# A change to a kernel

A Trainium2 kernel in Tile. Each change is traced through the code before it is run; then its result is given, and at the end why.

## The reference

~~~python
import jax, jax.numpy as jnp
from jax import lax
import numpy as np
D_MODEL = 1024
BATCH = 1
SEQ = 1024
DEPTH = 1
CHUNK = 64
MIX_WIDTH = D_MODEL
POOL_WIDTH = MIX_WIDTH // 2
POOL_WINDOWS = (2, 4, 8, 16)
POOL_GROUPS = len(POOL_WINDOWS)
POOL_GROUP_DIM = POOL_WIDTH // POOL_GROUPS
HGRN_WIDTH = MIX_WIDTH - POOL_WIDTH
HGRN_EXPAND = 128
HGRN_HEADS = HGRN_WIDTH // HGRN_EXPAND
HGRN_DK = HGRN_EXPAND
HGRN_DV = HGRN_WIDTH // HGRN_HEADS
IN_COLS = POOL_WIDTH + 4 * HGRN_WIDTH
D_FF = 2816
CONV_WIDTH = 3
LN_EPS = 1e-5
RMS_EPS = 1e-6
ALPHA = (2.0 * DEPTH) ** 0.25
BETA = (8.0 * DEPTH) ** -0.25
kernel_name = "hymba_pool_hgrn2_deepnorm_block"
def layer_norm(x, g, b):
    xf = x.astype(jnp.float32)
    mu = jnp.mean(xf, axis=-1, keepdims=True)
    var = jnp.mean(jnp.square(xf - mu), axis=-1, keepdims=True)
    y = (xf - mu) * lax.rsqrt(var + LN_EPS)
    return (y * g + b).astype(x.dtype)
def pool_mixer(xp, pool_w, pool_scale):
    B, T, _ = xp.shape
    xf = xp.astype(jnp.float32)
    cs0 = jnp.pad(jnp.cumsum(xf, axis=1), ((0, 0), (1, 0), (0, 0)))
    pos = jnp.arange(1, T + 1, dtype=jnp.float32)
    outs = []
    for gi, w in enumerate(POOL_WINDOWS):
        sl = slice(gi * POOL_GROUP_DIM, (gi + 1) * POOL_GROUP_DIM)
        c = cs0[..., sl]
        lagged = jnp.pad(c, ((0, 0), (w - 1, 0), (0, 0)))[:, :T]
        mean = (c[:, 1:] - lagged) / jnp.minimum(pos, float(w))[None, :, None]
        d = (mean - xf[..., sl]).astype(xp.dtype)
        outs.append(jnp.einsum('btc,cd->btd', d, pool_w[gi]))
    return jnp.concatenate(outs, axis=-1) * pool_scale
def hgrn2_mixer(q, f_pre, i, g, lb, gnorm_w):
    B, T, _ = q.shape
    nC = T // CHUNK
    H = HGRN_HEADS
    lbf = lb.astype(jnp.float32)
    forget = lbf + (1.0 - lbf) * jax.nn.sigmoid(f_pre.astype(jnp.float32))
    log_f = jnp.log(forget)
    k = 1.0 - forget
    qf = jax.nn.silu(q.astype(jnp.float32))
    def to_chunks(t, d):
        return t.astype(jnp.float32).reshape(B, nC, CHUNK, H, d).transpose(1, 0, 3, 2, 4)
    qh, lfh, kh = to_chunks(qf, HGRN_DK), to_chunks(log_f, HGRN_DK), to_chunks(k, HGRN_DK)
    vh = to_chunks(i, HGRN_DV)
    causal = jnp.tril(jnp.ones((CHUNK, CHUNK), dtype=bool))
    def step(S, inp):
        qc, lfc, kc, vc = inp
        b = jnp.cumsum(lfc, axis=2)
        diff = b[:, :, :, None, :] - b[:, :, None, :, :]
        decay = jnp.exp(jnp.where(causal[:, :, None], diff, -jnp.inf))
        scores = jnp.einsum('bhtd,bhsd,bhtsd->bhts', qc, kc, decay)
        o = jnp.einsum('bhts,bhse->bhte', scores, vc) \
            + jnp.einsum('bhtd,bhde->bhte', qc * jnp.exp(b), S)
        b_last = b[:, :, -1:, :]
        S = jnp.exp(b_last)[:, :, 0, :, None] * S \
            + jnp.einsum('bhsd,bhse->bhde', kc * jnp.exp(b_last - b), vc)
        return S, o
    S0 = jnp.zeros((B, H, HGRN_DK, HGRN_DV), jnp.float32)
    _, o = lax.scan(step, S0, (qh, lfh, kh, vh))
    o = o.transpose(1, 0, 3, 2, 4).reshape(B, T, H, HGRN_DV)
    o = o * lax.rsqrt(jnp.mean(jnp.square(o), axis=-1, keepdims=True) + RMS_EPS) * gnorm_w
    o = o * jax.nn.silu(g.astype(jnp.float32).reshape(B, T, H, HGRN_DV))
    return o.reshape(B, T, HGRN_WIDTH).astype(q.dtype)
def conv_gated_mlp(h, w_up, conv_w, conv_b, w_down):
    u = jnp.einsum('btd,df->btf', h, w_up)
    T = u.shape[1]
    up = jnp.pad(u, ((0, 0), (CONV_WIDTH - 1, 0), (0, 0)))
    uc = conv_b + sum(conv_w[j] * up[:, j:j + T] for j in range(CONV_WIDTH))
    a, v = jnp.split(uc, 2, axis=-1)
    return jnp.einsum('btf,fd->btd', jax.nn.gelu(a) * v, w_down)
def setup_inputs(seed: int = 0) -> dict:
    key = jax.random.key(seed)
    ks = jax.random.split(key, 16)
    n = jax.random.normal
    f32 = jnp.float32
    return {
        "x": n(ks[0], (BATCH, SEQ, D_MODEL), f32),
        "w_in": n(ks[1], (DEPTH, D_MODEL, IN_COLS), f32) * D_MODEL ** -0.5,
        "pool_w": n(ks[2], (DEPTH, POOL_GROUPS, POOL_GROUP_DIM, POOL_GROUP_DIM), f32) * POOL_GROUP_DIM ** -0.5,
        "pool_scale": 1.0 + 0.02 * n(ks[3], (DEPTH, POOL_WIDTH), f32),
        "hgrn_lb": n(ks[4], (DEPTH + 1, HGRN_WIDTH), f32),
        "hgrn_gnorm": 1.0 + 0.02 * n(ks[5], (DEPTH, HGRN_DV), f32),
        "w_out": n(ks[6], (DEPTH, MIX_WIDTH, D_MODEL), f32) * (MIX_WIDTH ** -0.5 * BETA),
        "ln1_g": 1.0 + 0.02 * n(ks[7], (DEPTH, D_MODEL), f32),
        "ln1_b": 0.02 * n(ks[8], (DEPTH, D_MODEL), f32),
        "w_up": n(ks[9], (DEPTH, D_MODEL, 2 * D_FF), f32) * D_MODEL ** -0.5,
        "conv_w": n(ks[10], (DEPTH, CONV_WIDTH, 2 * D_FF), f32) * CONV_WIDTH ** -0.5,
        "conv_b": 0.02 * n(ks[11], (DEPTH, 2 * D_FF), f32),
        "w_down": n(ks[12], (DEPTH, D_FF, D_MODEL), f32) * (D_FF ** -0.5 * BETA),
        "ln2_g": 1.0 + 0.02 * n(ks[13], (DEPTH, D_MODEL), f32),
        "ln2_b": 0.02 * n(ks[14], (DEPTH, D_MODEL), f32),
    }
def reference(x, w_in, pool_w, pool_scale, hgrn_lb, hgrn_gnorm, w_out, ln1_g, ln1_b,
              w_up, conv_w, conv_b, w_down, ln2_g, ln2_b):
    lb_all = jnp.cumsum(jax.nn.softmax(hgrn_lb.astype(jnp.float32), axis=0), axis=0)
    splits = [POOL_WIDTH, POOL_WIDTH + HGRN_WIDTH, POOL_WIDTH + 2 * HGRN_WIDTH,
              POOL_WIDTH + 3 * HGRN_WIDTH]
    h = x
    for l in range(DEPTH):
        proj = jnp.einsum('btd,dc->btc', h, w_in[l])
        xp, q, f_pre, i, g = jnp.split(proj, splits, axis=-1)
        y_a = pool_mixer(xp, pool_w[l], pool_scale[l])
        y_b = hgrn2_mixer(q, f_pre, i, g, lb_all[l], hgrn_gnorm[l])
        mix = jnp.einsum('btc,cd->btd', jnp.concatenate([y_a, y_b], axis=-1), w_out[l])
        h = layer_norm(ALPHA * h + mix, ln1_g[l], ln1_b[l])
        ffn = conv_gated_mlp(h, w_up[l], conv_w[l], conv_b[l], w_down[l])
        h = layer_norm(ALPHA * h + ffn, ln2_g[l], ln2_b[l])
    return h
_first_inputs = setup_inputs
def setup_inputs(seed=0):
    import zlib
    import numpy as np
    out = dict(_first_inputs(seed))
    spreads = {}
    factors = {'pool_scale': 8.0,
     'hgrn_lb': 2.865,
     'hgrn_gnorm': 8.0,
     'ln1_g': 2.728,
     'ln1_b': 2.846,
     'conv_b': 6.511,
     'ln2_g': 2.739,
     'ln2_b': 2.874}
    for name, (base, spread) in spreads.items():
        noise = np.random.default_rng([zlib.crc32(name.encode()), seed]).standard_normal(out[name].shape)
        drawn = base * np.exp(spread * noise) if base else spread * noise
        out[name] = __import__('jax').numpy.asarray(drawn.astype(out[name].dtype))
    for name, factor in factors.items():
        out[name] = (out[name] * factor).astype(out[name].dtype)
    return out
_narrow_inputs = setup_inputs
def setup_inputs(seed=0):
    out = dict(_narrow_inputs(seed))
    wider = {'pool_scale': 3.52, 'hgrn_gnorm': 4.19, 'ln2_g': 3.08, 'ln2_b': 3.08}
    for name, times in wider.items():
        mean = out[name].mean()
        out[name] = (mean + times * (out[name] - mean)).astype(out[name].dtype)
    return out
_drawn_inputs = setup_inputs
def setup_inputs(seed=0):
    import zlib
    import numpy as np
    out = dict(_drawn_inputs(seed))
    spreads = {}
    factors = {}
    for name, (base, spread) in spreads.items():
        noise = np.random.default_rng([zlib.crc32(name.encode()), seed]).standard_normal(out[name].shape)
        drawn = base * np.exp(spread * noise) if base else spread * noise
        out[name] = __import__('jax').numpy.asarray(drawn.astype(out[name].dtype))
    for name, factor in factors.items():
        out[name] = (out[name] * factor).astype(out[name].dtype)
    return out
~~~

## The kernel

This version passes the check below.

~~~python
from contextlib import ExitStack
import numpy as np
import concourse.bass as bass
import concourse.tile as tile
from concourse import mybir
from concourse._compat import with_exitstack
F32 = mybir.dt.float32
F32R = mybir.dt.float32r
U8 = mybir.dt.uint8
AF = mybir.ActivationFunctionType
ALU = mybir.AluOpType
AX = mybir.AxisListType
P = 128
T = 1024
D = 1024
KT = D // P
NH = 4
CW = 512
NC = T // P
NL = 7
DFF = 2816
NF = DFF // P
GRP = (2,) * 9 + (4,)
ALPHA = 2.0 ** 0.25
LN_EPS = 1e-5
RMS_EPS = 1e-6
PK_LB, PK_PS, PK_CW, PK_CB, PK_IC = 0, 8, 12, 12 + 6 * NF, 12 + 8 * NF
PK_GN = PK_IC + 64
PK_N = PK_GN + 1
SCRATCH = 1024
LEVEL_GAP = 4.0
@with_exitstack
def block_kernel(ctx: ExitStack, tc: tile.TileContext, x, xT, w_ct, w_i, pool_w, w_out, w_up, w_down, pk, rows, masks, ident, out):
    nc = tc.nc
    V, A, G, PE = nc.vector, nc.scalar, nc.gpsimd, nc.tensor
    const = ctx.enter_context(tc.tile_pool(name="const", bufs=1))
    lnp = ctx.enter_context(tc.tile_pool(name="lnp", bufs=1))
    small = ctx.enter_context(tc.tile_pool(name="small", bufs=4))
    rawp = ctx.enter_context(tc.tile_pool(name="rawp", bufs=3))
    big = ctx.enter_context(tc.tile_pool(name="big", bufs=1))
    wp = ctx.enter_context(tc.tile_pool(name="wp", bufs=5))
    ps = ctx.enter_context(tc.tile_pool(name="ps", bufs=4, space=bass.MemoryType.PSUM))
    def unit():
        return ps.tile([P, 1024], F32, tag="u", name="u")
    def raw(src, pieces=1):
        r = rawp.tile([P, 1024], F32, tag="raw", name="raw")
        c = 1024 // pieces
        for i in range(pieces):
            nc.sync.dma_start(out=r[:, i * c:(i + 1) * c], in_=src[:, i * c:(i + 1) * c])
        return r
    def split(r, h, l):
        A.activation(out=h, in_=r, func=AF.Copy)
        V.tensor_tensor(out=l, in0=r, in1=h.bitcast(F32), op=ALU.subtract)
    def wpair():
        return wp.tile([P, 1024], F32R, tag="wh", name="wh"), wp.tile([P, 1024], F32R, tag="wl", name="wl")
    def weight(src, pieces=1):
        r = raw(src, pieces)
        h, l = wpair()
        c = 1024 // pieces
        for i in range(pieces):
            s = slice(i * c, (i + 1) * c)
            split(r[:, s], h[:, s], l[:, s])
        return h, l
    halves = [slice(0, 512), slice(512, 1024)]
    def mm3(o, ah, al, bh, bl, start, stop):
        PE.matmul(o, lhsT=ah, rhs=bh, start=start, stop=False)
        PE.matmul(o, lhsT=ah, rhs=bl, start=False, stop=False)
        PE.matmul(o, lhsT=al, rhs=bh, start=False, stop=stop)
    clock = [0.0]
    sides = []
    def tick(us):
        clock[0] += us
    def side(gen):
        sides.append([clock[0], gen])
    def pump(drain=False):
        while True:
            due = [s for s in sides if drain or s[0] <= clock[0]]
            if not due:
                return
            s = min(due, key=lambda e: e[0])
            try:
                s[0] = max(s[0], clock[0]) + next(s[1])
            except StopIteration:
                sides.remove(s)
    pkt = const.tile([P, PK_N], F32, name="pkt")
    identt = const.tile([P, P], F32, name="identt")
    onest = const.tile([P, P], F32R, name="onest")
    maskt = const.tile([P, NL, 512], U8, name="maskt")
    lbt = const.tile([P, 2, NH], F32, name="lbt")
    epst = const.tile([P, 2], F32, name="epst")
    bh = big.tile([P, KT, T], F32R, name="bh")
    bl = big.tile([P, KT, T], F32R, name="bl")
    def load_x(k, pieces):
        r = rawp.tile([P, 1024], F32, tag="raw", name="rawx")
        c = 1024 // pieces
        for i in range(pieces):
            s = slice(i * c, (i + 1) * c)
            nc.sync.dma_start(out=r[:, s], in_=xT[k, :, s])
            split(r[:, s], bh[:, k, s], bl[:, k, s])
    hgp = tc.tile_pool(name="hgp", bufs=1)
    hg = hgp.__enter__()
    sets = [[hg.tile([P, 1024], F32, name=f"hg{i}_{j}") for j in range(5)] for i in range(2)]
    yo = [hg.tile([P, 1024], F32, name=f"yo{j}") for j in range(NH)]
    vt = [hg.tile([P, 2, CW], F32, name=f"vt{j}") for j in range(4)]
    def proj_c(u, w, k, n):
        ns = slice(n * 512, (n + 1) * 512)
        ks = slice(k * P, (k + 1) * P)
        mm3(u[:, ns], w[0][:, ks], w[1][:, ks], bh[:, k, ns], bl[:, k, ns], k == 0, k == KT - 1)
    def proj_tile(w, k_outer=False):
        u = unit()
        kn = [(k, n) for k in range(KT) for n in range(2)] if k_outer else [(k, n) for n in range(2) for k in range(KT)]
        for k, n in kn:
            proj_c(u, w, k, n)
            tick(0.65)
            pump()
        return u
    def proj_i(ws):
        for tp in range(4):
            u = unit()
            for hf in range(2):
                ts = slice((2 * tp + hf) * P, (2 * tp + hf + 1) * P)
                o = u[:, hf * 512:(hf + 1) * 512]
                for k in range(KT):
                    ks = slice((k % 2) * 512, (k % 2 + 1) * 512)
                    wh, wl = ws[k // 2]
                    mm3(o, bh[:, k, ts], bl[:, k, ts], wh[:, ks], wl[:, ks], k == 0, k == KT - 1)
                    tick(0.65)
                    pump()
            A.activation(out=vt[tp], in_=u.rearrange("p (a b) -> p a b", a=2), func=AF.Copy)
            done.add(("v", tp))
    done = set()
    def col(c):
        return c // 2 * P + c % 2 * 512
    def vchunk(c, hs):
        j = c // 2 + c % 2 * 4
        return vt[j // 2][:, j % 2, hs]
    def view(t, off, *dims):
        return bass.AP(tensor=t.tensor, offset=off, ap=[[1024, P], *dims])
    def natural(ap, e):
        v = ap.rearrange("p (q e t) -> p q e t", e=2, t=P)[:, :, e, :]
        return v[:, :, ::-1] if e else v
    def stored(ap, e):
        return ap[:, e * 512:(e + 1) * 512].rearrange("p (q t) -> p q t", t=P)
    def column_sums(v):
        h, l = wpair()
        split(v, h, l)
        yield 2.5
        u = unit()
        for n in range(2):
            PE.matmul(u[:, halves[n]], lhsT=onest, rhs=h[:, halves[n]], start=True, stop=False)
            PE.matmul(u[:, halves[n]], lhsT=onest, rhs=l[:, halves[n]], start=False, stop=True)
        tick(0.9)
        return u
    def hgrn_head(h, uf, uq):
        F, K, Q, QF, sc = sets[h % 2]
        A.activation(out=F, in_=uf, func=AF.Sigmoid)
        V.tensor_scalar(out=F, in0=F, scalar1=lbt[:, 1, h:h + 1], scalar2=lbt[:, 0, h:h + 1], op0=ALU.mult, op1=ALU.add)
        V.tensor_scalar(out=K, in0=F, scalar1=-1.0, scalar2=1.0, op0=ALU.mult, op1=ALU.add)
        A.activation(out=Q, in_=uq, func=AF.Sigmoid)
        V.tensor_tensor(out=Q, in0=uq, in1=Q, op=ALU.mult)
        V.tensor_tensor(out=QF, in0=Q, in1=F, op=ALU.mult)
        V.tensor_tensor(out=Q, in0=Q, in1=K, op=ALU.mult)
        G.memset(sc, 0.0)
        yield 5.0
        ud = yield from column_sums(Q)
        V.copy_predicated(out=sc.rearrange("p (o c) -> p o c", o=2),
                          mask=maskt[:, 0:1, :].broadcast_to([P, 2, 512]),
                          data=ud.rearrange("p (o c) -> p o c", o=2))
        for lv in range(NL):
            hh = 1 << lv
            nb = 256 // hh
            def first(t, run=1, n=None):
                return view(t, 0, [512 + hh, 2], [2 * hh, nb], [run, n or hh])
            def second(t, run=1, n=None):
                return view(t, hh, [512 - hh, 2], [2 * hh, nb], [run, n or hh])
            km = Q[:, halves[lv % 2]]
            A.activation(out=km.rearrange("p (b o t) -> p o b t", o=2, t=hh), in_=first(K), func=AF.Copy)
            yield 0.8
            ul = unit()
            for p in range(4):
                PE.matmul(ul[:, p * P:(p + 1) * P], lhsT=km[:, p * P:(p + 1) * P],
                          rhs=view(QF, p * P + hh, [2 * hh, 64 // hh], [512 - hh, 2], [1, hh]), start=True, stop=True)
            tick(0.9)
            V.tensor_tensor(out=first(K), in0=first(K), in1=second(F, 0), op=ALU.mult)
            V.tensor_tensor(out=second(QF), in0=second(QF), in1=first(F, 0), op=ALU.mult)
            o_t = "p (b o t) -> p o b t"
            V.copy_predicated(out=second(sc), mask=maskt[:, lv, :].rearrange(o_t, o=2, t=hh), data=ul[:, :512].rearrange(o_t, o=2, t=hh))
            V.tensor_tensor(out=view(F, 0, [512, 2], [2 * hh, nb]), in0=first(F, 1, 1).squeeze(3), in1=second(F, 1, 1).squeeze(3), op=ALU.mult)
            yield LEVEL_GAP
        while ("v", 3) not in done:
            yield 1.0
        hs = slice(h * P, (h + 1) * P)
        ut = unit()
        for c in range(NC - 1):
            PE.transpose(out=ut[:, c * P:(c + 1) * P], in_=K[:, col(c):col(c) + P], identity=identt)
        tick(1.0)
        KTr = Q
        A.activation(out=KTr[:, :7 * P], in_=ut[:, :7 * P], func=AF.Copy)
        yield 2.5
        up = unit()
        for c in range(NC - 1):
            PE.matmul(up[:, c * P:(c + 1) * P], lhsT=KTr[:, c * P:(c + 1) * P], rhs=vchunk(c, hs), start=True, stop=True)
        tick(1.5)
        S = K
        V.tensor_copy(out=S[:, 0:P], in_=up[:, 0:P])
        for c in range(1, NC - 1):
            cs = slice(c * P, (c + 1) * P)
            V.scalar_tensor_tensor(out=S[:, cs], in0=S[:, (c - 1) * P:c * P], scalar=F[:, col(c):col(c) + 1], in1=up[:, cs], op0=ALU.mult, op1=ALU.add)
        yield 4.0
        uo = unit()
        for c in range(NC):
            cs = slice(col(c), col(c) + P)
            PE.matmul(uo[:, cs], lhsT=vchunk(c, hs), rhs=sc[:, cs], start=True, stop=c == 0)
            if c:
                PE.matmul(uo[:, cs], lhsT=S[:, (c - 1) * P:c * P], rhs=QF[:, cs], start=False, stop=True)
        tick(3.3)
        sq = F
        A.activation(out=sq, in_=uo, func=AF.Square)
        us = yield from column_sums(sq)
        rs = Q
        A.activation(out=rs, in_=us, func=AF.Sqrt, scale=1.0 / P, bias=epst[:, 1:2])
        V.reciprocal(out=rs, in_=rs)
        V.scalar_tensor_tensor(out=yo[h], in0=uo, scalar=pkt[:, PK_GN:PK_GN + 1], in1=rs, op0=ALU.mult, op1=ALU.mult)
    def pool_group(g, u, bufs, y):
        b0, b1, b2 = bufs
        for e in range(2):
            A.activation(out=natural(b0, e), in_=stored(u, e), func=AF.Copy)
        cur = b0
        yield 1.0
        for i in range(g + 1):
            w = 1 << i
            nxt = b1 if i % 2 == 0 else b2
            V.tensor_tensor(out=nxt[:, w:], in0=cur[:, w:], in1=cur[:, :T - w], op=ALU.add)
            G.tensor_copy(out=nxt[:, :w], in_=cur[:, :w])
            cur = nxt
            yield 1.3
        w = 2 << g
        G.tensor_tensor(out=cur[:, :16], in0=cur[:, :16], in1=pkt[:, PK_IC + 16 * g:PK_IC + 16 * (g + 1)], op=ALU.mult)
        G.tensor_tensor(out=cur[:, :16], in0=cur[:, :16], in1=b0[:, :16], op=ALU.subtract)
        V.scalar_tensor_tensor(out=cur[:, 16:], in0=cur[:, 16:], scalar=1.0 / w, in1=b0[:, 16:], op0=ALU.mult, op1=ALU.subtract)
        yield 1.3
        dh, dl = wpair()
        split(cur, dh, dl)
        yield 3.0
        gs = slice(g * P, (g + 1) * P)
        u2 = unit()
        for n in range(2):
            ns = slice(n * 512, (n + 1) * 512)
            mm3(u2[:, ns], pwh[:, gs], pwl[:, gs], dh[:, ns], dl[:, ns], True, True)
        tick(1.3)
        A.activation(out=y, in_=u2, func=AF.Identity, scale=pkt[:, PK_PS + g:PK_PS + g + 1])
    w0 = weight(w_ct[0], 2)
    load_x(0, 2)
    w1 = weight(w_ct[1])
    load_x(1, 1)
    w2 = weight(w_ct[2])
    nc.sync.dma_start(out=pkt, in_=pk)
    u0, u1, u2 = unit(), unit(), unit()
    for k in range(KT):
        if k >= 2:
            load_x(k, 1)
        if k == KT - 1:
            wq1 = weight(w_ct[3])
        for u, w in ((u0, w0), (u1, w1), (u2, w2)):
            for n in range(2):
                proj_c(u, w, k, n)
    mraw = sets[1][0][:, :NL * P]
    nc.sync.dma_start(out=mraw, in_=masks)
    nc.sync.dma_start(out=identt, in_=ident)
    for lv in range(NL):
        G.tensor_copy(out=maskt[:, lv, :].rearrange("p (c t) -> p c t", t=P),
                      in_=mraw[:, lv * P:(lv + 1) * P].rearrange("p (o t) -> p o t", o=1).broadcast_to([P, 4, P]))
    ones = sets[1][1][:, :P]
    G.memset(ones, 1.0)
    A.activation(out=onest, in_=ones, func=AF.Copy)
    V.memset(epst[:, 0:1], -0.5)
    V.memset(epst[:, 1:2], RMS_EPS)
    l3 = pkt[:, PK_LB:PK_LB + 8].rearrange("p (r h) -> p r h", r=2)
    mx = small.tile([P, NH], F32, tag="mx", name="mx")
    ex = small.tile([P, 2, NH], F32, tag="ex", name="ex")
    V.tensor_tensor(out=mx, in0=l3[:, 0, :], in1=l3[:, 1, :], op=ALU.max)
    for r in range(2):
        V.tensor_tensor(out=ex[:, r, :], in0=l3[:, r, :], in1=mx, op=ALU.subtract)
    A.activation(out=ex, in_=ex, func=AF.Exp)
    V.tensor_tensor(out=mx, in0=ex[:, 0, :], in1=ex[:, 1, :], op=ALU.add)
    V.reciprocal(out=mx, in_=mx)
    V.tensor_tensor(out=lbt[:, 0, :], in0=ex[:, 0, :], in1=mx, op=ALU.mult)
    V.tensor_scalar(out=lbt[:, 1, :], in0=lbt[:, 0, :], scalar1=-1.0, scalar2=1.0, op0=ALU.mult, op1=ALU.add)
    side(hgrn_head(0, u0, u1))
    wi = [weight(w_i[j]) for j in range(4)]
    pump()
    uq1 = proj_tile(wq1)
    uf1 = u2
    side(hgrn_head(1, uf1, uq1))
    proj_i(wi)
    pwh, pwl = (hg.tile([P, 512], F32R, name=n) for n in ("pwh", "pwl"))
    rp = rawp.tile([P, 1024], F32, tag="raw", name="rawpw")
    nc.sync.dma_start(out=rp[:, :512], in_=pool_w)
    split(rp[:, :512], pwh, pwl)
    ya = [sets[0][3], sets[0][4], sets[1][3], sets[1][4]]
    pb = [hg.tile([P, 1024], F32, name=f"pb{j}") for j in range(3)]
    uf = None
    nxt = weight(w_ct[4])
    for j in range(4, 16):
        w = nxt
        if j < 15:
            nxt = weight(w_ct[j + 1])
        u = proj_tile(w, k_outer=j == 15)
        if j < 8:
            if j % 2 == 0:
                uf = u
            else:
                side(hgrn_head(j // 2, uf, u))
        elif j < 12:
            side(pool_group(11 - j, u, pb, ya[j - 8]))
        else:
            h = j - 12
            sg = pb[h % 3]
            A.activation(out=sg, in_=u, func=AF.Sigmoid)
            V.tensor_tensor(out=sg, in0=u, in1=sg, op=ALU.mult)
            V.tensor_tensor(out=yo[h], in0=yo[h], in1=sg, op=ALU.mult)
    pump(drain=True)
    for i, g in enumerate((3, 2, 1, 0)):
        split(ya[i], bh[:, g, :], bl[:, g, :])
    for h in range(NH):
        for e in range(2):
            split(stored(yo[h], e), natural(bh[:, 4 + h, :], e), natural(bl[:, 4 + h, :], e))
    hgp.__exit__(None, None, None)
    zp = ctx.enter_context(tc.tile_pool(name="zp", bufs=1, reuse_waits="tile"))
    z = [zp.tile([P, D], F32, name=f"z{t}") for t in range(NC)]
    def row(i, tag):
        r = lnp.tile([P, D], F32, tag=tag, name=f"row{i}")
        nc.sync.dma_start(out=r, in_=rows[i:i + 1, :].broadcast_to([P, D]))
        return r
    def rstd(mv):
        rs = small.tile([P, 1], F32, tag="rs", name="rs")
        G.tensor_scalar(out=rs, in0=mv[:, 1:2], scalar1=LN_EPS, scalar2=None, op0=ALU.add)
        G.tensor_tensor(out=rs, in0=rs, in1=epst[:, 0:1], op=ALU.pow)
        return rs
    def layer_norm(zt, gam, bet, st6, how, sink=None):
        mv = small.tile([P, 2], F32, tag="mv", name="mv")
        V.bn_aggr(out=mv, in_=st6.rearrange("p a b -> p (a b)"))
        rs = rstd(mv)
        parts = halves if how == "halves" else [slice(0, D)]
        for c in parts:
            V.scalar_tensor_tensor(out=zt[:, c], in0=zt[:, c], scalar=mv[:, 0:1], in1=gam[:, c], op0=ALU.subtract, op1=ALU.mult)
        for c in parts:
            V.scalar_tensor_tensor(out=zt[:, c], in0=zt[:, c], scalar=rs, in1=bet[:, c], op0=ALU.mult, op1=ALU.add)
            if sink is not None:
                nc.sync.dma_start(out=sink[:, c], in_=zt[:, c])
    def stats(zt, c, st6):
        V.bn_stats(out=st6[:, c.start // 512, :], in_=zt[:, c])
    w_rows = [None] * KT
    wop = tc.tile_pool(name="wop", bufs=1, side="right", reuse_waits="tile")
    wo_pool = wop.__enter__()
    def out_weight(k):
        if k < 5:
            return weight(w_out[k])
        r = raw(w_out[k])
        h, l = (wo_pool.tile([P, 1024], F32R, name=f"wo{n}{k}") for n in "hl")
        split(r, h, l)
        return h, l
    def out_proj(us, tl):
        for k in range(KT):
            if w_rows[k] is None:
                w_rows[k] = out_weight(k)
            wh, wl = w_rows[k]
            for u, t in zip(us, tl):
                ts = slice(t * P, (t + 1) * P)
                for n in range(2):
                    ns = slice(n * 512, (n + 1) * 512)
                    mm3(u[:, ns], bh[:, k, ts], bl[:, k, ts], wh[:, ns], wl[:, ns], k == 0, k == KT - 1)
    g1, b1_ = row(0, "g"), row(1, "b")
    def hidden(t):
        ut = unit()
        for k in range(KT):
            PE.transpose(out=ut[:, k * P:(k + 1) * P], in_=z[t][:, k * P:(k + 1) * P], identity=identt)
        ut3 = ut.rearrange("p (k t) -> p k t", t=P)
        ts = slice(t * P, (t + 1) * P)
        A.activation(out=bh[:, :, ts], in_=ut3, func=AF.Copy)
        V.tensor_tensor(out=bl[:, :, ts], in0=ut3, in1=bh[:, :, ts].bitcast(F32), op=ALU.subtract)
    late = []
    for tl in ((0, 1, 2), (3,), (4,), (5,), (6,), (7,)):
        us = [unit() for t in tl]
        out_proj(us, tl)
        for t in late:
            hidden(t)
        late = tl
        for u, t in zip(us, tl):
            xr = raw(x[t])
            V.scalar_tensor_tensor(out=z[t], in0=xr, scalar=ALPHA, in1=u, op0=ALU.mult, op1=ALU.add)
            st6 = small.tile([P, 2, 6], F32, tag="st6", name="st6")
            for c in halves:
                stats(z[t], c, st6)
            layer_norm(z[t], g1, b1_, st6, "whole")
    wop.__exit__(None, None, None)
    cvp = ctx.enter_context(tc.tile_pool(name="cvp", bufs=2, side="right", reuse_waits="tile"))
    gp = ctx.enter_context(tc.tile_pool(name="gp", bufs=5, side="right", reuse_waits="tile"))
    g2, b2 = row(2, "g"), row(3, "b")
    def up_mm(u, w, n):
        ns = slice(n * 512, (n + 1) * 512)
        for k in range(KT):
            ks = slice(k * P, (k + 1) * P)
            mm3(u[:, ns], w[0][:, ks], w[1][:, ks], bh[:, k, ns], bl[:, k, ns], k == 0, k == KT - 1)
    whole = [slice(0, T)]
    def conv(c, u, ft, part):
        cw = PK_CW + 3 * ft
        A.activation(out=c[:, part], in_=u[:, part], func=AF.Identity, scale=pkt[:, cw + 2:cw + 3], bias=pkt[:, PK_CB + ft:PK_CB + ft + 1])
        for j in (1, 0):
            o = slice(max(part.start, 2 - j), part.stop)
            i = slice(o.start - 2 + j, o.stop - 2 + j)
            V.scalar_tensor_tensor(out=c[:, o], in0=u[:, i], scalar=pkt[:, cw + j:cw + j + 1], in1=c[:, o], op0=ALU.mult, op1=ALU.add)
    def up_pair(f):
        wa, wv = weight(w_up[f]), weight(w_up[NF + f])
        ua, uv = unit(), unit()
        if f == 0:
            up_mm(ua, wa, 0)
            up_mm(uv, wv, 0)
            hidden(NC - 1)
            up_mm(ua, wa, 1)
            up_mm(uv, wv, 1)
        else:
            for u, w in ((ua, wa), (uv, wv)):
                for n in range(2):
                    up_mm(u, w, n)
        a, v = cvp.tile([P, T], F32, tag="ca", name="ca"), cvp.tile([P, T], F32, tag="cv", name="cv")
        gh, gl = gp.tile([P, T], F32R, tag="gh", name="gh"), gp.tile([P, T], F32R, tag="gl", name="gl")
        parts = halves if f == NF - 1 else whole
        for c in parts:
            conv(a, ua, f, c)
            A.activation(out=a[:, c], in_=a[:, c], func=AF.Gelu_apprx_tanh)
        for c in parts:
            conv(v, uv, NF + f, c)
            V.tensor_tensor(out=a[:, c], in0=a[:, c], in1=v[:, c], op=ALU.mult)
            split(a[:, c], gh[:, c], gl[:, c])
        return gh, gl
    def down(gi, fs, gs):
        ws = [weight(w_down[f]) for f in fs]
        for t in range(NC):
            ts = slice(t * P, (t + 1) * P)
            u = unit()
            for n in range(2):
                ns = slice(n * 512, (n + 1) * 512)
                for i, (gh, gl) in enumerate(gs):
                    mm3(u[:, ns], gh[:, ts], gl[:, ts], ws[i][0][:, ns], ws[i][1][:, ns], i == 0, i == len(gs) - 1)
            last = gi == len(GRP) - 1
            if not last:
                if gi == 0:
                    V.scalar_tensor_tensor(out=z[t], in0=z[t], scalar=ALPHA, in1=u, op0=ALU.mult, op1=ALU.add)
                else:
                    V.tensor_tensor(out=z[t], in0=u, in1=z[t], op=ALU.add)
                continue
            st6 = small.tile([P, 2, 6], F32, tag="st6", name="st6")
            for c in halves:
                V.tensor_tensor(out=z[t][:, c], in0=u[:, c], in1=z[t][:, c], op=ALU.add)
                stats(z[t], c, st6)
            layer_norm(z[t], g2, b2, st6, "whole" if t < NC - 1 else "halves", out[t * P:(t + 1) * P, :])
    f0 = 0
    pend = None
    for gi, n in enumerate(GRP):
        gs = []
        for i in range(n):
            gs.append(up_pair(f0 + i))
            if i == 0 and pend is not None:
                down(*pend)
        pend = (gi, list(range(f0, f0 + n)), gs)
        f0 += n
    down(*pend)
def _consts():
    s = np.arange(P)
    t = np.arange(P)
    masks = np.concatenate([s[:, None] // (1 << lv) == t[None, :] // (1 << lv) for lv in range(NL)], axis=1).astype(np.float32)
    ic = np.zeros((4, 16), np.float32)
    for g in range(4):
        ic[g] = 1.0 / np.minimum(np.arange(1, 17), 2 << g)
    return np.ascontiguousarray(masks), np.eye(P, dtype=np.float32), np.tile(ic.reshape(1, 64), (P, 1)).astype(np.float32)
def kernel(**inputs):
    import concourse.bacc as _bacc
    import concourse.tile as _tile
    from concourse import mybir as _mybir
    from concourse.bass_utils import run_bass_kernel_spmd as _run
    a = {k: np.asarray(v) for k, v in inputs.items()}
    x = a["x"][0]
    w_in = a["w_in"][0]
    def tiles(w):
        n = w.shape[1] // P
        return w.reshape(KT, P, n, P).transpose(2, 1, 0, 3).reshape(n, P, KT * P)
    wt = tiles(w_in)
    q0, f0 = 4, 8
    order = [f0, q0, f0 + 1, q0 + 1, f0 + 2, q0 + 2, f0 + 3, q0 + 3, 3, 2, 1, 0, 16, 17, 18, 19]
    w_i = w_in[:, 1536:1536 + CW].reshape(4, 2, P, CW).transpose(0, 2, 1, 3).reshape(4, P, 1024)
    chunks = np.arange(T).reshape(NC, P)
    order_t = np.concatenate([chunks[0::2].ravel(), chunks[1::2, ::-1].ravel()])
    masks, ident, ic = _consts()
    lb = a["hgrn_lb"].reshape(2, NH, P).transpose(2, 0, 1).reshape(P, 8)
    psc = a["pool_scale"][0].reshape(4, P).T
    cw = a["conv_w"][0].reshape(3, 2 * NF, P).transpose(2, 1, 0).reshape(P, 6 * NF)
    cb = a["conv_b"][0].reshape(2 * NF, P).T
    ins = {
        "x": x.reshape(NC, P, D),
        "xT": x.T[:, order_t].reshape(KT, P, T),
        "w_ct": wt[order],
        "w_i": w_i,
        "pool_w": a["pool_w"][0].transpose(1, 0, 2).reshape(P, 512),
        "w_out": a["w_out"][0].reshape(KT, P, D),
        "w_up": tiles(a["w_up"][0]),
        "w_down": a["w_down"][0].reshape(NF, P, D),
        "pk": np.concatenate([lb, psc, cw, cb, ic, a["hgrn_gnorm"][0].reshape(P, 1)], axis=1),
        "rows": np.concatenate([a["ln1_g"], a["ln1_b"], a["ln2_g"], a["ln2_b"]], axis=0),
        "masks": masks,
        "ident": ident,
    }
    nc = _bacc.Bacc("TRN2", target_bir_lowering=False, num_devices=1, dynamic_dma_scratch_size=SCRATCH)
    arrays, args = {}, []
    for name, v in ins.items():
        v = np.ascontiguousarray(v)
        arrays[f"in_{name}"] = v
        args.append(nc.dram_tensor(f"in_{name}", v.shape, _mybir.dt.from_np(v.dtype), kind="ExternalInput").ap())
    args.append(nc.dram_tensor("out_0", (T, D), F32, kind="ExternalOutput").ap())
    with _tile.TileContext(nc) as tc:
        block_kernel(tc, *args)
    r = _run(nc, [arrays], core_ids=[0])
    return r.results[0]["out_0"].reshape(1, T, D)
~~~

## The check

Each version is built for the chip and then run in the instruction-level simulator with its race detector on. The run must end, and the outputs must be finite and agree with the reference within bounds. A version can fail by a data race, a semaphore race, a deadlock, NaN or inf, wrong values, a read of memory that it has not written, or a refusal by the build. The simulator fills memory that was never written with NaN and refuses most reads of bytes that still belong to an earlier tile. Tile gives a tile its slot at its first write; tiles of one tag take their slots in the order in which the code first writes them, while other ready work may be reordered; a deadlock over slots is found when the kernel is built.

## Change 1, to the kernel above

~~~diff
--- before.py
+++ after.py
@@ -7,6 +7,7 @@
 F32 = mybir.dt.float32
 F32R = mybir.dt.float32r
 U8 = mybir.dt.uint8
+BF16 = mybir.dt.bfloat16
 AF = mybir.ActivationFunctionType
 ALU = mybir.AluOpType
 AX = mybir.AxisListType
@@ -28,7 +29,10 @@
 PK_GN = PK_IC + 64
 PK_N = PK_GN + 1
 SCRATCH = 1024
-LEVEL_GAP = 4.0
+SPLIT = 5
+SPREAD = (0,1,2,3,4,5,6)
+WARM = 8
+GAPS = (6, 0.8, 5, 2.5, 4.0, 2.5, 9)
 @with_exitstack
 def block_kernel(ctx: ExitStack, tc: tile.TileContext, x, xT, w_ct, w_i, pool_w, w_out, w_up, w_down, pk, rows, masks, ident, out):
     nc = tc.nc
@@ -61,7 +65,7 @@
             s = slice(i * c, (i + 1) * c)
             split(r[:, s], h[:, s], l[:, s])
         return h, l
-    halves = [slice(0, 512), slice(512, 1024)]
+    halves, whole = [slice(0, 512), slice(512, 1024)], slice(0, 1024)
     def mm3(o, ah, al, bh, bl, start, stop):
         PE.matmul(o, lhsT=ah, rhs=bh, start=start, stop=False)
         PE.matmul(o, lhsT=ah, rhs=bl, start=False, stop=False)
@@ -90,16 +94,10 @@
     epst = const.tile([P, 2], F32, name="epst")
     bh = big.tile([P, KT, T], F32R, name="bh")
     bl = big.tile([P, KT, T], F32R, name="bl")
-    def load_x(k, pieces):
-        r = rawp.tile([P, 1024], F32, tag="raw", name="rawx")
-        c = 1024 // pieces
-        for i in range(pieces):
-            s = slice(i * c, (i + 1) * c)
-            nc.sync.dma_start(out=r[:, s], in_=xT[k, :, s])
-            split(r[:, s], bh[:, k, s], bl[:, k, s])
     hgp = tc.tile_pool(name="hgp", bufs=1)
     hg = hgp.__enter__()
     sets = [[hg.tile([P, 1024], F32, name=f"hg{i}_{j}") for j in range(5)] for i in range(2)]
+    kmt = [lnp.tile([P, 1024], F32, tag=n, name=f"km{n}") for n in "gb"]
     yo = [hg.tile([P, 1024], F32, name=f"yo{j}") for j in range(NH)]
     vt = [hg.tile([P, 2, CW], F32, name=f"vt{j}") for j in range(4)]
     def proj_c(u, w, k, n):
@@ -141,10 +139,12 @@
         return v[:, :, ::-1] if e else v
     def stored(ap, e):
         return ap[:, e * 512:(e + 1) * 512].rearrange("p (q t) -> p q t", t=P)
-    def column_sums(v):
+    def sums_split(v):
         h, l = wpair()
         split(v, h, l)
-        yield 2.5
+        return h, l
+    def sums(hl):
+        h, l = hl
         u = unit()
         for n in range(2):
             PE.matmul(u[:, halves[n]], lhsT=onest, rhs=h[:, halves[n]], start=True, stop=False)
@@ -161,11 +161,7 @@
         V.tensor_tensor(out=QF, in0=Q, in1=F, op=ALU.mult)
         V.tensor_tensor(out=Q, in0=Q, in1=K, op=ALU.mult)
         G.memset(sc, 0.0)
-        yield 5.0
-        ud = yield from column_sums(Q)
-        V.copy_predicated(out=sc.rearrange("p (o c) -> p o c", o=2),
-                          mask=maskt[:, 0:1, :].broadcast_to([P, 2, 512]),
-                          data=ud.rearrange("p (o c) -> p o c", o=2))
+        yield GAPS[0] if h else GAPS[6]
         for lv in range(NL):
             hh = 1 << lv
             nb = 256 // hh
@@ -173,20 +169,27 @@
                 return view(t, 0, [512 + hh, 2], [2 * hh, nb], [run, n or hh])
             def second(t, run=1, n=None):
                 return view(t, hh, [512 - hh, 2], [2 * hh, nb], [run, n or hh])
-            km = Q[:, halves[lv % 2]]
+            km = kmt[h % 2][:, halves[lv % 2]]
             A.activation(out=km.rearrange("p (b o t) -> p o b t", o=2, t=hh), in_=first(K), func=AF.Copy)
-            yield 0.8
+            yield GAPS[1]
             ul = unit()
             for p in range(4):
                 PE.matmul(ul[:, p * P:(p + 1) * P], lhsT=km[:, p * P:(p + 1) * P],
                           rhs=view(QF, p * P + hh, [2 * hh, 64 // hh], [512 - hh, 2], [1, hh]), start=True, stop=True)
             tick(0.9)
+            if lv == 0:
+                diag = sums_split(Q)
+            if lv == 2:
+                ud = sums(diag)
+                V.copy_predicated(out=sc.rearrange("p (o c) -> p o c", o=2),
+                                  mask=maskt[:, 0:1, :].broadcast_to([P, 2, 512]),
+                                  data=ud.rearrange("p (o c) -> p o c", o=2))
             V.tensor_tensor(out=first(K), in0=first(K), in1=second(F, 0), op=ALU.mult)
             V.tensor_tensor(out=second(QF), in0=second(QF), in1=first(F, 0), op=ALU.mult)
             o_t = "p (b o t) -> p o b t"
             V.copy_predicated(out=second(sc), mask=maskt[:, lv, :].rearrange(o_t, o=2, t=hh), data=ul[:, :512].rearrange(o_t, o=2, t=hh))
             V.tensor_tensor(out=view(F, 0, [512, 2], [2 * hh, nb]), in0=first(F, 1, 1).squeeze(3), in1=second(F, 1, 1).squeeze(3), op=ALU.mult)
-            yield LEVEL_GAP
+            yield GAPS[2]
         while ("v", 3) not in done:
             yield 1.0
         hs = slice(h * P, (h + 1) * P)
@@ -196,7 +199,7 @@
         tick(1.0)
         KTr = Q
         A.activation(out=KTr[:, :7 * P], in_=ut[:, :7 * P], func=AF.Copy)
-        yield 2.5
+        yield GAPS[3]
         up = unit()
         for c in range(NC - 1):
             PE.matmul(up[:, c * P:(c + 1) * P], lhsT=KTr[:, c * P:(c + 1) * P], rhs=vchunk(c, hs), start=True, stop=True)
@@ -206,7 +209,7 @@
         for c in range(1, NC - 1):
             cs = slice(c * P, (c + 1) * P)
             V.scalar_tensor_tensor(out=S[:, cs], in0=S[:, (c - 1) * P:c * P], scalar=F[:, col(c):col(c) + 1], in1=up[:, cs], op0=ALU.mult, op1=ALU.add)
-        yield 4.0
+        yield GAPS[4]
         uo = unit()
         for c in range(NC):
             cs = slice(col(c), col(c) + P)
@@ -216,10 +219,15 @@
         tick(3.3)
         sq = F
         A.activation(out=sq, in_=uo, func=AF.Square)
-        us = yield from column_sums(sq)
+        sp = sums_split(sq)
+        yield GAPS[5]
+        us = sums(sp)
         rs = Q
         A.activation(out=rs, in_=us, func=AF.Sqrt, scale=1.0 / P, bias=epst[:, 1:2])
-        V.reciprocal(out=rs, in_=rs)
+        for i in range(4):
+            c = slice(i * 256, (i + 1) * 256)
+            V.reciprocal(out=rs[:, c], in_=rs[:, c])
+            yield 2.0
         V.scalar_tensor_tensor(out=yo[h], in0=uo, scalar=pkt[:, PK_GN:PK_GN + 1], in1=rs, op0=ALU.mult, op1=ALU.mult)
     def pool_group(g, u, bufs, y):
         b0, b1, b2 = bufs
@@ -249,21 +257,42 @@
             mm3(u2[:, ns], pwh[:, gs], pwl[:, gs], dh[:, ns], dl[:, ns], True, True)
         tick(1.3)
         A.activation(out=y, in_=u2, func=AF.Identity, scale=pkt[:, PK_PS + g:PK_PS + g + 1])
-    w0 = weight(w_ct[0], 2)
-    load_x(0, 2)
-    w1 = weight(w_ct[1])
-    load_x(1, 1)
-    w2 = weight(w_ct[2])
-    nc.sync.dma_start(out=pkt, in_=pk)
-    u0, u1, u2 = unit(), unit(), unit()
+    warm = const.tile([P, 512], BF16, name="warm")
+    V.memset(warm, 0.0)
+    uw = unit()
+    for i in range(WARM):
+        PE.matmul(uw[:, :512], lhsT=warm[:, :P], rhs=warm, start=True, stop=True)
+    stage = sets[0] + sets[1][2:]
+    first, rest = slice(0, P), slice(P, 1024)
+    ws = [wpair() for j in range(3)]
+    def load(src, r, h, l, c, q=nc.sync):
+        q.dma_start(out=r[:, c], in_=src[:, c])
+        split(r[:, c], h[:, c], l[:, c])
+    def load_w(j, c, q=nc.sync):
+        load(w_ct[j], stage[j], *ws[j], c, q)
+    def load_x(k, c):
+        load(xT[k], stage[3 + k % 5], bh[:, k, :], bl[:, k, :], c)
+    load_w(0, first, nc.scalar)
+    load_x(0, halves[0])
+    load_x(0, halves[1])
+    load_w(1, first)
+    load_w(2, first)
+    load_w(0, rest)
+    load_x(1, whole)
+    load_w(1, rest)
+    load_w(2, rest)
+    us = [unit() for j in range(3)]
     for k in range(KT):
         if k >= 2:
-            load_x(k, 1)
+            load_x(k, whole)
+        if k == KT - 2:
+            nc.sync.dma_start(out=pkt, in_=pk)
         if k == KT - 1:
             wq1 = weight(w_ct[3])
-        for u, w in ((u0, w0), (u1, w1), (u2, w2)):
+        for u, w in zip(us, ws):
             for n in range(2):
                 proj_c(u, w, k, n)
+    u0, u1, u2 = us
     mraw = sets[1][0][:, :NL * P]
     nc.sync.dma_start(out=mraw, in_=masks)
     nc.sync.dma_start(out=identt, in_=ident)
@@ -300,11 +329,11 @@
     ya = [sets[0][3], sets[0][4], sets[1][3], sets[1][4]]
     pb = [hg.tile([P, 1024], F32, name=f"pb{j}") for j in range(3)]
     uf = None
-    nxt = weight(w_ct[4])
+    ahead = [weight(w_ct[4])]
     for j in range(4, 16):
-        w = nxt
-        if j < 15:
-            nxt = weight(w_ct[j + 1])
+        while len(ahead) < 3 and j + len(ahead) < 16:
+            ahead.append(weight(w_ct[j + len(ahead)]))
+        w = ahead.pop(0)
         u = proj_tile(w, k_outer=j == 15)
         if j < 8:
             if j % 2 == 0:
@@ -337,10 +366,25 @@
         G.tensor_scalar(out=rs, in0=mv[:, 1:2], scalar1=LN_EPS, scalar2=None, op0=ALU.add)
         G.tensor_tensor(out=rs, in0=rs, in1=epst[:, 0:1], op=ALU.pow)
         return rs
-    def layer_norm(zt, gam, bet, st6, how, sink=None):
+    late_shift = []
+    def layer_norm(zt, gam, bet, st6, how, sink=None, last=False):
         mv = small.tile([P, 2], F32, tag="mv", name="mv")
         V.bn_aggr(out=mv, in_=st6.rearrange("p a b -> p (a b)"))
         rs = rstd(mv)
+        while late_shift:
+            late_shift.pop()()
+        if how == "spread":
+            V.scalar_tensor_tensor(out=zt, in0=zt, scalar=mv[:, 0:1], in1=gam, op0=ALU.subtract, op1=ALU.mult)
+            A.activation(out=zt, in_=zt, func=AF.Identity, scale=rs)
+            def shift(c):
+                G.tensor_tensor(out=zt[:, c], in0=zt[:, c], in1=bet[:, c], op=ALU.add)
+                nc.sync.dma_start(out=sink[:, c], in_=zt[:, c])
+            if last:
+                shift(halves[0])
+                late_shift.append(lambda: shift(halves[1]))
+            else:
+                shift(whole)
+            return
         parts = halves if how == "halves" else [slice(0, D)]
         for c in parts:
             V.scalar_tensor_tensor(out=zt[:, c], in0=zt[:, c], scalar=mv[:, 0:1], in1=gam[:, c], op0=ALU.subtract, op1=ALU.mult)
@@ -402,7 +446,6 @@
         for k in range(KT):
             ks = slice(k * P, (k + 1) * P)
             mm3(u[:, ns], w[0][:, ks], w[1][:, ks], bh[:, k, ns], bl[:, k, ns], k == 0, k == KT - 1)
-    whole = [slice(0, T)]
     def conv(c, u, ft, part):
         cw = PK_CW + 3 * ft
         A.activation(out=c[:, part], in_=u[:, part], func=AF.Identity, scale=pkt[:, cw + 2:cw + 3], bias=pkt[:, PK_CB + ft:PK_CB + ft + 1])
@@ -425,7 +468,7 @@
                     up_mm(u, w, n)
         a, v = cvp.tile([P, T], F32, tag="ca", name="ca"), cvp.tile([P, T], F32, tag="cv", name="cv")
         gh, gl = gp.tile([P, T], F32R, tag="gh", name="gh"), gp.tile([P, T], F32R, tag="gl", name="gl")
-        parts = halves if f == NF - 1 else whole
+        parts = halves if f == NF - 1 else [whole]
         for c in parts:
             conv(a, ua, f, c)
             A.activation(out=a[:, c], in_=a[:, c], func=AF.Gelu_apprx_tanh)
@@ -438,23 +481,27 @@
         ws = [weight(w_down[f]) for f in fs]
         for t in range(NC):
             ts = slice(t * P, (t + 1) * P)
-            u = unit()
-            for n in range(2):
-                ns = slice(n * 512, (n + 1) * 512)
+            last = gi == len(GRP) - 1
+            st6 = small.tile([P, 2, 6], F32, tag="st6", name="st6") if last else None
+            us = [unit(), unit()] if last and t >= SPLIT else [unit()] * 2
+            def drain(u, c):
+                V.tensor_tensor(out=z[t][:, c], in0=u[:, c], in1=z[t][:, c], op=ALU.add)
+                stats(z[t], c, st6)
+            for u, c in zip(us, halves):
                 for i, (gh, gl) in enumerate(gs):
-                    mm3(u[:, ns], gh[:, ts], gl[:, ts], ws[i][0][:, ns], ws[i][1][:, ns], i == 0, i == len(gs) - 1)
-            last = gi == len(GRP) - 1
+                    mm3(u[:, c], gh[:, ts], gl[:, ts], ws[i][0][:, c], ws[i][1][:, c], i == 0, i == len(gs) - 1)
+                if last and t >= SPLIT:
+                    drain(u, c)
             if not last:
                 if gi == 0:
                     V.scalar_tensor_tensor(out=z[t], in0=z[t], scalar=ALPHA, in1=u, op0=ALU.mult, op1=ALU.add)
                 else:
                     V.tensor_tensor(out=z[t], in0=u, in1=z[t], op=ALU.add)
                 continue
-            st6 = small.tile([P, 2, 6], F32, tag="st6", name="st6")
-            for c in halves:
-                V.tensor_tensor(out=z[t][:, c], in0=u[:, c], in1=z[t][:, c], op=ALU.add)
-                stats(z[t], c, st6)
-            layer_norm(z[t], g2, b2, st6, "whole" if t < NC - 1 else "halves", out[t * P:(t + 1) * P, :])
+            if t < SPLIT:
+                for c in halves:
+                    drain(u, c)
+            layer_norm(z[t], g2, b2, st6, "spread" if t in SPREAD else "whole" if t < NC - 1 else "halves", out[t * P:(t + 1) * P, :], t == NC - 2)
     f0 = 0
     pend = None
     for gi, n in enumerate(GRP):
~~~

### Trace

1. The hunks, in order.
- Constants: `BF16`, `SPLIT`, `SPREAD`, `WARM`, `GAPS`. `LEVEL_GAP` goes and `whole` becomes a slice.
- Old `load_x` goes. `kmt` takes lnp tags "g" and "b".
- `column_sums` becomes `sums_split` plus `sums`.
- In `hgrn_head`, `km` moves from `Q` to `kmt`. The diagonal is split at lv 0 and merged at lv 2. Gaps change, and the reciprocal comes in four pieces with four yields.
- Start: bf16 warm matmuls into a "u" unit, staging in `sets`, weight loads in pieces.
- `ahead` keeps up to three weights. `layer_norm` gains "spread". `down` uses two units from t=5 in the last group.

2. Space. Const is 1024+512+512+3584+32+32+1024 = 6720 bytes, and lnp is 8192 (`kmt` shares the rows' tags and size). Small is about 768, rawp 12288, big 65536, wp 40960 and hg 22 x 4096 = 90112. The sum is about 224576. The active 229376 less `SCRATCH` 1024 is 228352, so it fits.

3. Start. `stage` has 8 tiles: 0..2 hold weights, and `stage[3 + k % 5]` holds x. k=5 reuses tile 3 after the split of k=0, an order Tile tracks. `mraw` and `ones` are `sets[1][0]` and `sets[1][1]`, outside `stage`. For k=0 the weight columns are 0:128, written by `load_w(j, first)`; the rest precede k=1. `warm` is memset before use, and its output is 512 fp32, one bank. This closes.

4. Does the late diagonal merge alter `sc`? Level lv writes `second(sc)`, where row block and column block differ, so never the diagonal. Mask 0 selects only the diagonal. `Q` keeps q*K until `KTr = Q`, since `km` left it. The order of merges is free.

5. Slots of wp. During `proj_i` four `wi` pairs are live, head 0's `diag` is the fifth, and head 1's `diag` is a sixth. It waits for head 0's sums at lv 2, which depend on head 0's pair and a unit, not on head 1's pair. Other ready work may pass the blocked split, so no cycle shows. Later there are three weights plus one diagonal or pool pair, within 5.

6. The generators share `sets` and rely on the build-time clock: the code order they are pumped in is the order that Tile preserves between their conflicting accesses to those tiles. `ya = [sets[0][3], ...]`, and `F, K, Q, QF, sc = sets[h % 2]` makes `sets[0][3]` the `QF` of heads 0 and 2. `pool_group(3, u, pb, ya[0])` starts after j=8 and ends with `A.activation(out=y, ...)`. Head 2 still reads `rhs=QF[:, cs]` in its `uo` loop. Which comes first?

7. Is head 0 out of set 0 when head 2 starts? `("v", 3)` is set near clock 52 + 14.4 = 66.4. Head 0 then needs 2.5+4+2.5+8 = 17 plus rounding, about 90. Head 2 starts after 72.8 + 27.8 = 100.6. It is out.

8. Clock from head 2's `side` set to 0. Each projection step adds 0.65. `max(s[0], clock[0])` is evaluated before `next`, so a generator's own tick does not lengthen its gap.
- Head 2 starts at 0.65 and is due at 6.65. It runs lv 0 `km` at 7.15, lv 0 matmuls at 8.45, lv 1 at 15.2, and lv 2 at 21.95 with two ticks of 0.9, to 23.75.
- 32 steps plus 3.6 gives 24.4: head 3 is queued, starting at 25.05.
- Head 2 lv 3 runs at 28.3, head 3 lv 0 at 32.45, head 2 lv 4 at 34.65.
- 48 steps plus 6.3 gives 37.5: j=8 ends and pool group 3 is queued.

9. Pool group 3 starts at 38.15. Its four additions run at 39.7, 41.9, 43.2 and 44.5, with head 2 lv 5 at 41.0. The combination runs at 46.95, after head 3's lv 2. At 48.25 head 2 runs lv 6 and becomes due at 48.25 + 5.0 = 53.25. At 49.15 the pool splits and becomes due at 52.15. At 51.75 head 3's lv 3 ticks to 52.65, where the pool step is due and runs: it writes `ya[0]`.

10. Head 2 is due only at 53.25 for its transposes, then must yield 2.5 and 4.0 before `uo`, so near 60. The pool write therefore stands before the `uo` matmuls in program order, by two generator steps and about 7 units of clock. That gap is not a rounding matter.

11. Does the same count fit the passing code? There the first gap is 5, the column sums add 2.5, and levels cost 0.8+4.0. Replayed, j=8 ends at 39.3, head 2's `uo` is due at 53.5 and the pool's last step at 54.0. Both are run in the pump at 53.85, the earlier due first, so `uo` precedes the write. The margin was 0.5. The longer `GAPS[2]` of 5 over seven levels removes it.

12. What does the hardware see? Tile takes the traced order: the activation into `sets[0][3]` waits for lv 6's `second(QF)` update, and the `uo` matmuls wait for the activation. That is ordered, so it is not a race. All 1024 columns of `QF` were written, so nothing unwritten is read. The matmul `lhsT=S[...], rhs=QF[:, cs]` for c=1..7 multiplies the carried state by group 3's scaled pool output instead of the decayed query. Values stay finite and `yo[2]` is wrong in 128 channels. RMS scaling does not repair a changed direction. It flows through `w_out`, both norms and the MLP.

13. Remaining places.
- `rs` pieces cover 0:1024, and `uo` stays held for four more yields. With head 0, head 1 and `uf` that is three units, and `us` is the fourth. Both `us` fall before j=5's unit, so no cycle shows.
- "spread" uses GPSIMD on SBUF only, which the Trainium skill's ban on GPSIMD touching PSUM allows. t=6's second half is emitted by t=7's `layer_norm`.
- In `down`'s last group, t<5 uses one unit for both halves, while t>=5 drains each unit separately over its own written columns.
- `[whole]` matches its use.

14. Forecast: the build and the run should end. The fault met first is head 2's `QF` being overwritten by pool group 3 ahead of `uo`, fixed in program order on every schedule. The expected failure is finite wrong values. A slot cycle is a lesser possibility.

Verdict before the run: it gives wrong values (chance of passing: 7 in 100).

### Result

The version gave wrong values.

~~~text
output 0 (1, 1024, 1024): relative error 3.559e-01 (under 2e-2 is asked for); farthest at (0, 554, 474): -3.19071888923645 for 2.7999260425567627
~~~

## Trying a fix

Steps 9, 10 and 12 already found it: relative error 3.559e-01 at (0, 554, 474) is finite wrong values from pool group 3 overwriting head 2's `QF`. A repair must order each pool write behind its head's `uo`; groups 1 and 0 share head 3's tiles likewise.

~~~diff
--- before.py
+++ after.py
@@ -218,4 +218,5 @@
                 PE.matmul(uo[:, cs], lhsT=S[:, (c - 1) * P:c * P], rhs=QF[:, cs], start=False, stop=True)
         tick(3.3)
+        done.add(("o", h))
         sq = F
         A.activation(out=sq, in_=uo, func=AF.Square)
@@ -251,4 +252,6 @@
         split(cur, dh, dl)
         yield 3.0
+        while ("o", 3 - g // 2) not in done:
+            yield 1.0
         gs = slice(g * P, (g + 1) * P)
         u2 = unit()
~~~

Groups 3 and 2 now wait for head 2's `uo`, groups 1 and 0 for head 3's, before writing `y`. The wait stands after the split, so `pb` is free for the next group. Held pairs peak at five: three weights, one pool pair, one `sums_split`; units stay within four. Replayed, both heads finish before the `yo` products. The risk is a slot cycle or a hidden second fault. Chance of passing: 88 in 100.

The patched version passed the check.

The run confirms the cause: the added token and the one loop that waits for it alone bring the values within bounds and open no slot cycle; no chip ran it. They cure the fault and keep every `GAPS` value. Where a group reaches the loop before its head's `uo`, as group 3 does, the wait also holds back its `mm3`, though only the last activation has to stand behind `uo`. The reuse of `pb` and the `yo[h]` products still rest on the clock, and tokens would secure them too.

## Why change 1 failed

The rule is that Tile orders accesses as they are traced, so a tile that changes owner is safe only when the last read of the old owner is emitted before the first write of the new one. Here nothing but the build-time clock kept that order. Before the change it held by 0.5 units, which the longer `GAPS[2]` over seven levels used up; moving the column sums into the levels took a 2.5 yield away and so worked the other way.

A chip would compute the same wrong result, since the wrong order is in the program (not run).

The trace in hindsight. The forecast was right, and by the true cause. Steps 8 to 10 decided it: the replay reproduces 24.4, 37.5 and 52.65.

Step 10's "about 7 units of clock" holds: `tick(1.3)` stands before the activation, so the write is emitted at 53.95 and `uo` at 61.25, which is 7.3 later.

Step 5, "plus one diagonal or pool pair", is false: early in j=4, heads 1 and 0 both split `sq` before either sum, so two pairs join three weights. That is still exactly 5, so its conclusion holds.

The failing run settles the doubts over slot cycles in steps 5 and 13, for it ended. In the patched version the pool pair lives longer, from the split past head 2's `sums_split(sq)`, and the replay again counts 5; that run ended too.

To carry over. When a change alters the yields of build-time generators that share tiles, replay the clock and check that every last read of a reused tile is emitted before the new owner's first write; a dependency tracker orders accesses only as they are traced.
